# A change to a kernel

A Trainium2 kernel in raw Bass. Each change is traced through the code before it is run; then its result is given, and at the end why.

## The inputs

From the reference program:

~~~python
D_MODEL = 1024
BATCH = 1
SEQ = 256
DEPTH = 2
N_A_LAYERS = DEPTH // 2
N_B_LAYERS = DEPTH - N_A_LAYERS
NORM_EPS = 1e-6
MEM_LEN = 256
MEM_HEADS = 4
MEM_HEAD_DIM = D_MODEL // 8
MEM_WIDTH = MEM_HEADS * MEM_HEAD_DIM
SSD_HEAD_DIM = 64
SSD_INNER = 3 * D_MODEL // 2
SSD_HEADS = SSD_INNER // SSD_HEAD_DIM
SSD_GROUPS = 4
SSD_STATE = 128
CONV_WIDTH = 4
SSD_CHUNK = 128
DT_MIN = 1e-3
DT_MAX = 1e-1
CONV_CH = SSD_INNER + 2 * SSD_GROUPS * SSD_STATE
A_IN_WIDTH = SSD_INNER + CONV_CH + SSD_HEADS + MEM_WIDTH
A_MIX_WIDTH = SSD_INNER + MEM_WIDTH
HEAD_DIM = 64
Q_HEADS = D_MODEL // HEAD_DIM
KV_HEADS = 4
WINDOW = 128
ATTN_BLOCK = 128
ROT_DIM = HEAD_DIM // 4
ROPE_THETA = 500000.0
Q_WIDTH = Q_HEADS * HEAD_DIM
KV_WIDTH = KV_HEADS * HEAD_DIM
B_MIX_WIDTH = Q_WIDTH + MEM_WIDTH
N_EXPERT_GROUPS = 4
EXPERTS_PER_GROUP = 8
N_EXPERTS = N_EXPERT_GROUPS * EXPERTS_PER_GROUP
TOP_K_IN_GROUP = 2
D_EXPERT = D_MODEL // 2
kernel_name = 'yoco_ssd_swa_sink_memory_hmoe'
~~~

The reference program's inputs, by name, type and shape:

~~~text
x: float32 [1, 256, 1024]
mem: float32 [1, 256, 1024]
a_norm_w: float32 [1, 1024]
a_in_w: float32 [1, 1024, 4632]
a_conv_w: float32 [1, 4, 2560]
a_conv_b: float32 [1, 2560]
a_dt_bias: float32 [1, 24]
a_a_log: float32 [1, 24]
a_d_skip: float32 [1, 24]
a_gnorm_w: float32 [1, 1536]
a_out_w: float32 [1, 2048, 1024]
kv_norm_w: float32 [1024]
w_kv: float32 [1024, 512]
b_norm_w: float32 [1, 1024]
b_in_w: float32 [1, 1024, 1536]
b_sinks: float32 [1, 16]
b_out_w: float32 [1, 1536, 1024]
mem_norm_w: float32 [2, 1024]
mem_w_kv: float32 [2, 1024, 1024]
ffn_norm_w: float32 [2, 1024]
router_group_w: float32 [2, 1024, 4]
router_group_b: float32 [2, 4]
router_expert_w: float32 [2, 1024, 32]
router_expert_b: float32 [2, 32]
w_gate: float32 [2, 32, 1024, 512]
w_up: float32 [2, 32, 1024, 512]
w_down: float32 [2, 32, 512, 1024]
final_norm_w: float32 [1024]
~~~

## The kernel

This version passes the check below. Parts that the changes do not touch are left out, as marked.

~~~python
from contextlib import ExitStack
import numpy as np
import concourse.bass as bass
from concourse import mybir
F32 = mybir.dt.float32
I32 = mybir.dt.int32
ALU = mybir.AluOpType
ACT = mybir.ActivationFunctionType
X = mybir.AxisListType.X
P = 128
D = 1024
KD = D // P
SEQ = 256
NT = SEQ // P
EPS = 1e-6
# ... lines 16 to 62 left out
UNITS_OF = units_of()
NU = len(UNITS_OF)
# ... lines 65 to 70 left out
        for half in range(2):
            for what in ("gate", "up"):
                jobs += [("expert", layer, u, what, half, q) for q in range(P // toks)]
        for half in range(2):
# ... lines 75 to 83 left out
        for half in range(2):
# ... lines 85 to 88 left out
    for layer in range(2):
# ... lines 90 to 115 left out
def cut(ap, **sizes):
    (name, size), = sizes.items()
    return ap.rearrange(f"p ({name} z) -> p {name} z", **{name: size})
# ... lines 119 to 122 left out
class Core:
    def __init__(self, nc, ins, out, ctx):
        self.nc, self.ins, self.out, self.ctx = nc, ins, out, ctx
# ... lines 126 to 129 left out
        self.h, self.mkv1, self.memT1 = self.sb("h", NT * D), self.sb("mkv1", GRAN), self.sb("memT1", GRAN)
        self.mkT1, self.mv1 = self.mkv1[:, 0:1024], self.mkv1[:, 1024:2048]
        self.xs = self.sb("xs", NT * D)
        self.work = self.sb("work", WORK)
        self.small = self.sb("small", SMALL)
        self.norm_ss = self.sb("norm_ss", 8)
        self.norm_r = self.sb("norm_r", 8)
# ... lines 137 to 140 left out
        self.most = ctx.enter_context(nc.sbuf_tensor("most", [P, 1], I32))
# ... lines 142 to 146 left out
        self.final_w = self.sem("final_w")
# ... lines 148 to 159 left out
    def sem(self, name):
        return self.ctx.enter_context(self.nc.semaphore(name))
    def sems(self, stage, names):
        for n in names.split():
            if (stage, n) not in self.of_stage:
                self.of_stage[stage, n] = self.sem(f"{stage}_{n}")
        return {n: self.of_stage[stage, n] for n in names.split()}
    def clear(self, eng, *stages):
        for (stage, _), sem in self.of_stage.items():
            if stage in stages:
                eng.sem_clear(sem)
# ... lines 171 to 182 left out
    def wait_job(self, eng, job):
        slot, nth = JOB_AT[job]
        eng.wait_ge(self.w_loaded[slot], 16 * nth)
    def wait_tile(self, eng, n):
        for half in range(2):
            self.wait_job(eng, ("mixer", n, half))
# ... lines 189 to 224 left out
        for half in range(2):
            self.load_mixer_half(sp, n, half)
class Units:
    def __init__(self, core, order, freed, holds=None, first=()):
        self.core, self.freed = core, freed
# ... lines 230 to 236 left out
        free, user, self.of, self.before = [*first, *[b for b in range(NBANK) if b not in first]], {}, {}, {}
# ... lines 238 to 247 left out
    def bank(self, key):
        return self.core.banks[self.of[key]]
# ... lines 250 to 252 left out
    def wait_done(self, eng, key):
        eng.wait_ge(self.core.units_done, self.at[key] + 1)
def transposes(c, pe, out, blocks, last_inc=True):
    for i, block in enumerate(blocks):
        ins = pe.transpose(out[:, i * P:(i + 1) * P], block, c.f("ident"))
# ... lines 258 to 261 left out
        ins = pe.matmul(out[:, t * 256:(t + 1) * 256], cut(qT, h=4)[:, h, t * P:(t + 1) * P], cut(kT, h=4)[:, h, :],
                        start=True, stop=True)
# ... lines 264 to 266 left out
        ins = pe.matmul(out[:, 0:256], cut(v, m=2)[:, m, h * P:(h + 1) * P], cut(pT, m=2)[:, m, :],
                        start=(m == 0), stop=(m == 1))
# ... lines 269 to 276 left out
        ins = pe.matmul(U.bank(("out", q))[:, :], cut(mT, h=4)[:, h, (q // 2) * P:(q // 2) * P + P],
                        c.rows_at(n, h)[:, 512 * (q % 2):512 * (q % 2) + 512], start=(h == 0), stop=False)
    if h == 3:
        ins.then_inc(s["out_tile"], 1)
def out_rows(c, pe, U, s, src, n, tiles, i):
    t, last = i // 2, n + tiles - 1
    def some(t, m, halves):
        c.wait_tile(pe, m)
        for half in halves:
# ... lines 286 to 295 left out
    some(t, last, (i % 2,)).then_inc(c.units_done, 1)
# ... lines 297 to 300 left out
        ins = pe.matmul(out, lhsT(k), rhs(k), start=(k == 0), stop=(k == n - 1))
    ins.then_inc(c.units_done, 1)
class Norm:
    def __init__(self, c, src, at, by_act, by_dve, xs=None):
        self.c, self.src, self.by_act, self.by_dve = c, cut(src, t=NT), by_act, by_dve
        self.xs = cut((c.xs if xs is None else xs)[:, :], t=NT)
        self.ss, self.r = ([v[:, at + t:at + t + 1] for t in range(NT)] for v in (c.norm_ss, c.norm_r))
    def warm(self, act):
        act.activation(self.c.norm_r[:, 6:7], self.c.norm_ss[:, 4:5], ACT.Sqrt)
    def act(self, act, t, steps=3):
        act.activation(self.xs[:, t, :], self.src[:, t, :], ACT.Square, accum_out=self.ss[t]).then_inc(self.by_act, 1)
        act.wait_ge(self.by_dve, steps * t + 1)
        act.activation(self.r[t], self.ss[t], ACT.Sqrt).then_inc(self.by_act, 1)
    def dve(self, dve, t):
        dve.wait_ge(self.by_act, 2 * t + 1)
        dve.tensor_scalar(self.ss[t], self.ss[t], 1.0 / D, EPS, ALU.mult, ALU.add).then_inc(self.by_dve, 1)
        dve.wait_ge(self.by_act, 2 * t + 2)
        dve.reciprocal(self.r[t], self.r[t]).then_inc(self.by_dve, 1)
# ... lines 319 to 321 left out
def copy_h(c, layer, q):
    return c.h[:, 512 * q:512 * q + 512], c.banks[SUMS[layer][q]][:, :]
def norm_T_units(c, pe, out, i, xs=None):
    xs = (c.xs if xs is None else xs)[:, :].rearrange("q (t k p) -> q t k p", t=NT, k=KD)
    transposes(c, pe, out, [xs[:, t, 2 * i + kk, :] for kk in range(2) for t in range(NT)])
class Router:
# ... lines 328 to 333 left out
        self.c, self.U, self.s, self.layer, self.xnT = c, U, s, layer, xnT
        self.ss, self.r = ([v[:, 4 + t:5 + t] for t in range(NT)] for v in (c.norm_ss, c.norm_r))
# ... lines 336 to 343 left out
        return cut(self.xnT, k=KD)[:, 4 * (i % 2):4 * (i % 2) + 4, P * (i // 2):P * (i // 2) + P]
    def pool_weights(self, pool):
        c, w = self.c, self.c.f(f"route_w{self.layer}")
        pool.tensor_tensor(cut(w, k=KD), cut(w, k=KD), spread_last(c.f(f"ffn_rows{self.layer}"), NG + NE), ALU.mult).then_inc(self.s["rw_ready"], 1)
    def act(self, act, key):
        c, U, s = self.c, self.U, self.s
        kind, i = key
        if kind == "x2T" and i % 2 == 0:
            t = i // 2
            U.wait_done(act, key)
            act.activation(self.x2T(i), cut(U.bank(key), k=4), ACT.Copy).then_inc(s["x2T_act"], 1)
            act.wait_ge(s["h_new"], 2 * t + 2)
            h, xs = cut(c.h, t=NT)[:, t, :], cut(c.xs[:, :], t=NT)[:, t, :]
            act.activation(xs, h, ACT.Square, accum_out=self.ss[t]).then_inc(s["n2_act"], 1)
            act.wait_ge(s["n2_dve"], 2 * t + 1)
            act.activation(self.r[t], self.ss[t], ACT.Sqrt).then_inc(s["n2_act"], 1)
            act.wait_ge(s["n2_dve"], 2 * t + 2)
            act.activation(xs.rearrange("q (h k p) -> q h p k", h=2, k=4), h.rearrange("q (h p k) -> q h p k", h=2, k=4), ACT.Copy,
                           scale=self.r[t]).then_inc(s["n2_act"], 1)
# ... lines 363 to 397 left out
    def dve(self, dve, key):
        c, U, s = self.c, self.U, self.s
        kind, i = key
        if kind == "out":
            U.wait_done(dve, key)
            hq = c.h[:, 512 * i:512 * i + 512]
            dve.tensor_tensor(hq, hq, U.bank(key)[:, :], ALU.add).then_inc(s["h_new"], 1)
        elif kind == "x2T" and i % 2:
# ... lines 406 to 409 left out
            dve.tensor_scalar(self.ss[t], self.ss[t], 1.0 / D, EPS, ALU.mult, ALU.add).then_inc(s["n2_dve"], 1)
            dve.wait_ge(s["n2_act"], 3 * t + 2)
            dve.reciprocal(self.r[t], self.r[t]).then_inc(s["n2_dve"], 1)
        elif kind == "router":
            U.wait_done(dve, key)
            dve.wait_ge(s["n2_dve"], 2 * i + 2)
            dve.scalar_tensor_tensor(out=cut(self.lg, t=NT)[:, i, :], in0=U.bank(key)[:, 0:NG + NE], scalar=self.r[i],
                                     in1=c.f(f"route_b{self.layer}"), op0=ALU.mult, op1=ALU.add).then_inc(s["rt_dve"], 1)
# ... lines 418 to 428 left out
        def step(ins, used_next=True):
# ... lines 430 to 441 left out
        step(dve.tensor_reduce(cut(self.m1, t=NT), lg, X, ALU.max), False)
# ... lines 443 to 453 left out
        step(dve.tensor_reduce(cut(self.i_, t=NT), eq, X, ALU.min), False)
# ... lines 455 to 462 left out
        step(dve.tensor_reduce(cut(self.m2, t=NT), l2, X, ALU.max))
        step(dve.tensor_tensor(eq, l2, per_group(self.m2), ALU.is_ge))
        step(dve.tensor_tensor(eq, eq, index8, ALU.mult))
        step(dve.tensor_reduce(cut(self.i_, t=NT), eq, X, ALU.min))
# ... lines 467 to 481 left out
        def step(ins, used_next=True):
# ... lines 483 to 488 left out
        step(dve.tensor_reduce(self.gs, cut(self.ge, t=NT), X, ALU.add))
# ... lines 490 to 493 left out
        step(dve.tensor_tensor(cut(self.w1, t=NT), cut(self.w1, t=NT), spread_last(self.gs, NG), ALU.mult))
# ... lines 495 to 500 left out
def mixer_a(c, block):
# ... lines 502 to 506 left out
    s = c.sems("mixer", names)
# ... lines 508 to 512 left out
    with ctx:
# ... lines 514 to 552 left out
        def freed(kind, i):
# ... lines 554 to 557 left out
            return {"ss": (s["rb_dve"], 1), "dtp": (s["dtp_ev"], 1), "dt": (s["dt_dve"], 1), "conv": (s["conv_dve"], conv_done(i + 1)), "acT": (s["acT_ev"], 1),
# ... lines 559 to 568 left out
        def tile_used(n):
# ... lines 570 to 573 left out
            last = {8: ("q", 3), 9: ("mk", 3), 10: ("mv", 1)}
            if n in last:
                return c.units_done, U.at[last[n]] + 1
# ... lines 577 to 583 left out
        experts = Experts(c, 0)
# ... lines 585 to 634 left out
        def _(act):
            act.wait_ge(ld_first, 16)
            act.activation(c.norm_r[:, 6:7], c.f("ones", 0, 1), ACT.Sqrt)
            for k in range(KD):
                act.wait_ge(ld_xT[min(k // 2, 2)], 16)
                act.activation(cut(xTw, k=KD)[:, k, :], cut(xT, k=KD)[:, k, :], ACT.Copy, scale=c.f("a_norm", k, k + 1)).then_inc(s["xw_ev"], 1)
            act.wait_ge(s["rb_dve"], 1)
            act.activation(rb[:, :], rb[:, :], ACT.Sqrt).then_inc(s["rb_act"], 1)
            for key in order:
# ... lines 644 to 647 left out
                if key in squares_at:
                    act.wait_ge(c.units_done, U.at["st", 3] + 1)
                    for st in squares_at[key]:
# ... lines 651 to 653 left out
                        act.activation(sq[st % 2], cut(zs, t=NT)[:, st // 4, GW * (st % 4):GW * (st % 4) + GW], ACT.Square,
                                       accum_out=gss[:, st:st + 1]).then_inc(s["g_act"], 1)
                if key == ("outm", 1):
                    act.wait_ge(s["g_dve"], 1)
                    act.activation(gss[:, :], gss[:, :], ACT.Sqrt).then_inc(s["g_act"], 1)
# ... lines 659 to 661 left out
                if kind == "dtp":
                    U.wait_done(act, key)
                    act.activation(dtT, bank[:, 0:SEQ], ACT.Copy).then_inc(s["dtp_ev"], 1)
                    act.wait_ge(ld_small, 16)
                elif kind == "acT":
                    U.wait_done(act, key)
                    act.activation(acT, bank[0:NT * SSD_HEADS, 0:P], ACT.Copy).then_inc(s["acT_ev"], 1)
                elif kind == "memT":
# ... lines 670 to 672 left out
                    for kk in range(2):
                        k = 2 * i + kk
                        act.activation(cut(memnT, k=KD)[:, k, :], bank[:, kk * 256:(kk + 1) * 256], ACT.Copy,
                                       scale=c.f("mem_norm0", k, k + 1)).then_inc(s["memT_ev"], 1)
                elif kind == "dt":
                    act.wait_ge(s["dt_dve"], 2)
                    act.activation(t_[:, :], t_[:, :], ACT.Exp, scale=-1.0).then_inc(s["dt_act"], 1)
# ... lines 680 to 686 left out
                elif kind == "xtok":
                    U.wait_done(act, key)
                    act.activation(cut(xtok, t=NT)[:, i // 3, 512 * (i % 3):512 * (i % 3) + 512], bank[:, :], ACT.Copy).then_inc(s["xtok_ev"], 1)
                elif kind == "bt":
                    U.wait_done(act, key)
                    act.activation(bt[:, :], bank[:, :], ACT.Copy).then_inc(s["bt_ev"], 1)
# ... lines 693 to 696 left out
                elif kind == "q":
                    U.wait_done(act, key)
                    act.wait_ge(s["acum_stored"], 16)
                    act.activation(cut(qT, h=4)[:, i, :], bank[:, 0:256], ACT.Copy).then_inc(s["q_ev"], 1)
                elif kind == "mk":
                    U.wait_done(act, key)
                    act.activation(cut(mkT, h=4)[:, i, :], bank[:, 0:256], ACT.Copy).then_inc(s["mk_ev"], 1)
                elif kind == "mv":
                    U.wait_done(act, key)
                    act.activation(cut(mv, m=2)[:, i, :], bank[:, :], ACT.Copy).then_inc(s["mv_ev"], 1)
# ... lines 707 to 709 left out
                elif kind == "st":
                    U.wait_done(act, key)
                    act.activation(cut(state, g=4)[:, i, :], bank[:, 0:GW], ACT.Copy).then_inc(s["st_ev"], 1)
                elif kind == "sc":
                    U.wait_done(act, key)
                    act.wait_ge(s["sm_max"], 2 * i + 2)
                    for t in range(NT):
                        act.activation(cut(ex[i % 2], t=NT)[:, t, :], cut(bank, t=NT)[:, t, :], ACT.Exp, scale=MEM_SCALE,
                                       bias=smc[:, 16 + 2 * i + t:17 + 2 * i + t],
                                       accum_out=smc[:, 32 + 2 * i + t:33 + 2 * i + t]).then_inc(s["sm_act"], 1)
                elif kind == "pT":
                    U.wait_done(act, key)
                    act.activation(pTs, bank[:, :], ACT.Copy).then_inc(s["pt_ev"], 1)
                elif kind == "pv":
                    U.wait_done(act, key)
                    act.activation(cut(mT, h=4)[:, i, :], bank[:, 0:256], ACT.Copy).then_inc(s["pv_ev"], 1)
                elif kind == "yT" and i % 2 == 0:
                    U.wait_done(act, key)
                    for b in range(3):
                        j = 3 * (i % 4) + b
                        act.activation(cut(yT, t=NT)[:, i // 4, j * P:(j + 1) * P], bank[:, b * P:(b + 1) * P], ACT.Copy,
                                       scale=c.f("gnorm", j, j + 1)).then_inc(s["yT_act"], 1)
# ... lines 732 to 765 left out
        def _(pe):
            pe.wait_ge(ld_first, 16)
            for key in pe_order:
# ... lines 769 to 792 left out
                elif kind == "ss":
# ... lines 794 to 883 left out
        def _(dve):
# ... lines 885 to 897 left out
            def norm_x():
                U.wait_done(dve, ("ss", 0))
                dve.tensor_scalar(rb[:, :], U.bank(("ss", 0))[:, 0:SEQ], 1.0 / D, EPS, ALU.mult, ALU.add).then_inc(s["rb_dve"], 1)
                dve.wait_ge(s["rb_act"], 1)
                dve.reciprocal(rb[:, :], rb[:, :]).then_inc(s["rb_dve"], 1)
# ... lines 903 to 913 left out
            for key in order:
# ... lines 915 to 918 left out
                if key == ("outm", 1):
                    step = chain(s["g_dve"])
                    dve.wait_ge(s["g_act"], 8)
                    step(dve.tensor_scalar(gss[:, :], gss[:, :], 1.0 / GW, EPS, ALU.mult, ALU.add))
                    dve.wait_ge(s["g_act"], 9)
                    step(dve.reciprocal(gss[:, :], gss[:, :]))
# ... lines 925 to 930 left out
                if kind == "dt":
# ... lines 932 to 934 left out
                    step(dve.tensor_tensor(cut(dtx, t=NT), cut(bank[:, 0:48], t=NT), spread_mid(c.f("dt_bias"), NT), ALU.add))
                    step(dve.scalar_tensor_tensor(out=t_[:, :], in0=dtx[:, :], scalar=-1.0, in1=dtx[:, :], op0=ALU.mult, op1=ALU.max))
                    dve.wait_ge(s["dt_act"], 2)
                    step(dve.tensor_scalar(s_[:, :], t_[:, :], 2.0, None, ALU.add))
                    step(dve.reciprocal(s_[:, :], s_[:, :]))
# ... lines 940 to 942 left out
                    for q in (13, 11, 9, 7, 5, 3):
                        step(dve.scalar_tensor_tensor(out=t_[:, :], in0=t_[:, :], scalar=1.0 / q, in1=s2[:, :], op0=ALU.add, op1=ALU.mult))
                    step(dve.scalar_tensor_tensor(out=t_[:, :], in0=t_[:, :], scalar=1.0, in1=s_[:, :], op0=ALU.add, op1=ALU.mult))
                    step(dve.tensor_scalar(dt[:, :], dtx[:, :], 0.0, None, ALU.max))
                    step(dve.scalar_tensor_tensor(out=dt[:, :], in0=t_[:, :], scalar=2.0, in1=dt[:, :], op0=ALU.mult, op1=ALU.add))
                    step(dve.scalar_tensor_tensor(out=cut(adt, t=NT), in0=cut(dt, t=NT), scalar=-1.0, in1=spread_mid(ea[:, :], NT),
                                                  op0=ALU.mult, op1=ALU.mult))
                elif kind == "conv":
# ... lines 951 to 960 left out
                    step(dve.tensor_scalar(a, bank[:, 0:SEQ], c.f("conv_w", 4 * i + 3, 4 * i + 4), c.f("conv_b", i, i + 1), ALU.mult, ALU.add))
                    for back in (1, 2, 3):
                        step(dve.scalar_tensor_tensor(out=a[:, back:], in0=bank[:, 0:SEQ - back], scalar=c.f("conv_w", 4 * i + 3 - back, 4 * i + 4 - back),
                                                      in1=a[:, back:], op0=ALU.mult, op1=ALU.add))
# ... lines 965 to 969 left out
                elif kind == "memT":
                    dve.wait_ge(s["memT_ev"], 2 * i + 2)
                    dve.tensor_tensor(cut(c.memT1[:, :], k=KD)[:, 2 * i:2 * i + 2, :], cut(bank[:, :], k=2), spread_last(c.f("mem_norm1", 2 * i, 2 * i + 2), SEQ),
# ... lines 973 to 1000 left out
                elif kind == "pT":
                    step = chain(s["sm_dve"], 2 * i)
                    dve.wait_ge(s["sm_act"], 2 * i + 2)
                    step(dve.reciprocal(smc[:, 48 + 2 * i:50 + 2 * i], smc[:, 32 + 2 * i:34 + 2 * i]))
                    step(dve.tensor_tensor(cut(ex[i % 2], t=NT), cut(ex[i % 2], t=NT), spread_last(smc[:, 48 + 2 * i:50 + 2 * i], 256), ALU.mult))
                elif kind == "yd":
# ... lines 1007 to 1014 left out
                    if ch:
                        y_step(dve.tensor_tensor(yt[:, :], bank[:, 0:GW], yt[:, :], ALU.add))
                        y_step(dve.tensor_tensor(yt[:, :], xd[i % 2][:, :], yt[:, :], ALU.add))
                    else:
                        dve.wait_ge(s["z_ev"], 6)
                        y_step(dve.tensor_tensor(yt[:, :], bank[:, 0:GW], xd[i % 2][:, :], ALU.add))
                    y_step(dve.tensor_tensor(z, z, yt[:, :], ALU.mult))
                elif kind == "yT" and i % 2:
                    U.wait_done(dve, key)
                    at = 3 * (i % 4)
                    dve.tensor_tensor(cut(cut(yT, t=NT)[:, i // 4, at * P:(at + 3) * P], b=3), cut(bank[:, 0:3 * P], b=3),
                                      spread_last(c.f("gnorm", at, at + 3), P), ALU.mult).then_inc(s["yT_dve"], 1)
# ... lines 1027 to 1033 stand in the diff
    ORDERED = 13
    def __init__(self, c, layer):
        self.c, self.layer = c, layer
        self.s, self.o = c.sems("main", self.MAIN), c.sems("over", self.OVER)
        self.side = SIDE if layer == 0 else []
    def allocate(self):
        c, layer = self.c, self.layer
# ... lines 1041 to 1043 left out
        self.sums = [c.banks[i] for i in SUMS[layer]]
        self.b_gate, self.b_up, self.b_gather, self.b_turn = (c.banks[i] for i in range(NBANK) if i not in SUMS[layer])
        self.b_down = [self.b_gate, self.b_up]
    def weights(self, e, what, half):
        w = self.c.ins["w_" + what][self.layer, bass.ds(e, 1)]
# ... lines 1049 to 1055 left out
        _, _, u, what, half, q = job
# ... lines 1057 to 1060 left out
        return cut(self.c.slot(job), j=2)[:, :, 512 * out:512 * out + 512]
    def released(self, job):
        if job[0] == "mem":
            return self.s["side_done"], 2 * job[1] + 2
        _, layer, u, what, half, _ = job
        if what == "down":
            return self.s["down_done"], 2 * u + half + 1
        return self.c.w_used, 4 * (layer * NU + u) + 2 * half + (what == "up") + 1
    def quads(self, eng):
        eng.wait_ge(self.s["ordered"], self.ORDERED)
        loaded = [eng.value_load(self.c.quad_at[0:1, i:i + 1], min_val=0, max_val=QUADS - 1) for i in range(1, QUADS)]
# ... lines 1072 to 1081 left out
        else:
            half, what = (n - 8) // 2, "down"
            dst, loaded = cut(self.over_tile(n), j=2), self.o[f"down{half}_loaded"]
        sp.dma_start(dst, self.weights(p * 2 + q, what, half)).then_inc(loaded, 16)
# ... lines 1086 to 1093 stand in the diff
            eng.wait_ge(self.o["scattered"], OVER_ROUNDS * self.PAIRS + 1)
        eng.nop()
    def block(self, block, router):
        c, layer, s, o = self.c, self.layer, self.s, self.o
        jobs = expert_jobs(layer)
        @block.sync
        def _(sp):
            quad = [0] * QUADS
            for n, job in enumerate(jobs):
                if n < FIRST_JOBS[layer]:
                    continue
                if job == ("expert", layer, 2, "gate", 0, 0):
                    quad, most = self.quads(sp), self.beyond(sp)
# ... lines 1107 to 1112 left out
            for job in jobs:
                if self.in_two(job):
                    sp.dma_start(self.column_half(job, 1), self.job_source(job, quad)[:, :, 512:1024]).then_inc(s["rest_loaded"], 16)
            def body(rnd, p, n):
                sp.wait_ge(o["scattered"], n + 1)
                for i in range(12):
                    self.load_over(sp, p, i)
            if layer == 0:
# ... lines 1121 to 1124 left out
            else:
                final_w = c.ins["final_norm_w"].rearrange("(o n) -> o n", o=1)
                sp.wait_ge(*self.released(JOB_OF[MEMT, max(nth for slot, nth in JOB_OF if slot == MEMT)]))
                sp.dma_start(c.memT1[:, 0:D], final_w.broadcast_to([P, D])).then_inc(c.final_w, 16)
            sp.wait_ge(*self.released(jobs[-1]))
            self.over_rounds(sp, most, body)
        @block.vector
        def _(dve):
# ... lines 1133 to 1138 left out
            def pick(u):
                T = UNITS_OF[u][2]
# ... lines 1141 to 1144 left out
            def gated(u):
                T = UNITS_OF[u][2]
# ... lines 1147 to 1149 left out
            def gathered(half, signal, bank=self.b_gather):
                dve.tensor_tensor(cut(self.xg[:, 512 * half:512 * half + 512], k=4), cut(bank, k=4),
                                  spread_last(c.f(f"ffn_norm{layer}", 4 * half, 4 * half + 4), P), ALU.mult).then_inc(signal, 1)
# ... lines 1153 to 1155 left out
            def rank(ins):
                ranked[0] += 1
                ins.then_inc(s["ordered"], 1)
                dve.wait_ge(s["ordered"], ranked[0])
# ... lines 1160 to 1163 left out
            def rank_quads():
                rank(dve.tensor_reduce(full, cut(c.counts[:, :], q=q), X, ALU.max))
                rank(dve.scalar_tensor_tensor(out=key, in0=full, scalar=16.0, in1=c.f("index8"), op0=ALU.mult, op1=ALU.add))
                rank(dve.tensor_scalar(key[:, 0:1], key[:, 0:1], 1e5, None, ALU.add))
                rank(dve.tensor_tensor(cut(more, i=q), spread_mid(key, q), spread_last(key, q), ALU.is_gt))
                rank(dve.tensor_reduce(place, cut(more, i=q), X, ALU.add))
                rank(dve.tensor_scalar(place, place, -100.0, None, ALU.add))
            def quad_of_place():
                rank(dve.tensor_tensor(cut(hit, r=q), spread_mid(place, q), spread_last(c.f("index8"), q), ALU.is_equal))
                rank(dve.tensor_tensor(cut(hit, r=q), cut(hit, r=q), spread_mid(c.f("index8"), q), ALU.mult))
                rank(dve.tensor_reduce(full, cut(hit, r=q), X, ALU.add))
                rank(dve.tensor_scalar(c.quad_at[:, :], full, 100.0, None, ALU.add))
                rank(dve.tensor_scalar(place, place, WIDE - 100.0, -TOKS / 2, ALU.is_lt, ALU.mult))
                rank(dve.scalar_tensor_tensor(out=cut(rest, q=q), in0=cut(c.counts[:, :], q=q), scalar=-TOKS / 2, in1=spread_last(place, IN_QUAD),
                                              op0=ALU.add, op1=ALU.add))
                rank(dve.tensor_reduce(c.most[:, :], rest, X, ALU.max))
                assert ranked[0] == self.ORDERED
            def beyond_places():
                for t in range(NT):
                    dve.scalar_tensor_tensor(out=cut(cut(c.over[:, :], t=NT)[:, t, :], q=q), in0=cut(cut(c.pos[:, :], t=NT)[:, t, :], q=q), scalar=-TOKS / 2,
                                             in1=spread_last(place, IN_QUAD), op0=ALU.add, op1=ALU.add).then_inc((s["ordered"], o["scattered"])[t], 1)
            def unit(u):
                last = u == NU - 1
                gated(u)
                if not last:
# ... lines 1189 to 1191 left out
                if not last:
# ... lines 1193 to 1195 left out
                dve.tensor_copy(self.y[1][:, :], self.b_down[1][:, :]).then_inc(s["y1_ready"], 1)
                if not last:
# ... lines 1198 to 1205 left out
            router.weigh(dve)
            dve.wait_ge(s["gathered"], 2)
            gathered(1, s["xg_ready"], self.b_turn)
            dve.wait_ge(router.s["rt_dve"], router.GATES)
# ... lines 1210 to 1216 stand in the diff
                    for q in range(2):
                        e = bass.ds(p * 2 + (t * NE + q), 1)
                        at = slice((2 * t + q) * TOKS, (2 * t + q + 1) * TOKS)
                        dve.tensor_scalar(self.pick[:, at], iota, c.over[:, e], None, ALU.is_equal).then_inc(o["pick"], 1)
# ... lines 1221 to 1224 left out
                dve.wait_ge(o["silu_done"], n + 1)
                dve.tensor_tensor(self.hid[:, :].rearrange("q (h j p) -> q h p j", h=2, j=2), by_half(self.silu), by_half(self.b_up), ALU.mult).then_inc(o["hid_ready"], 1)
                dve.wait_ge(o["down_done"], n * 2 + 2)
                dve.tensor_copy(self.y[1][:, :], self.b_down[1][:, :]).then_inc(o["y_ready"], 1)
# ... lines 1229 to 1235 stand in the diff
                if u in self.side:
                    i = self.side.index(u)
                    for part in range(2):
                        act.wait_ge(s["side_done"], 2 * i + part + 1)
                        act.activation((c.mkT1, c.mv1)[i][:, 512 * part:512 * part + 512], (self.b_gather, self.b_turn)[part][:, :],
                                       ACT.Copy).then_inc(s["side_ev"], 1)
                act.wait_ge(*self.released(("expert", layer, u, "up", 1, 0)))
                act.activation(self.silu[:, :], self.b_gate[:, :], ACT.Silu).then_inc(s["silu_done"], 1)
                act.wait_ge(s["turned"], u + 1)
                for half in range(2):
                    act.activation(self.turned[:, 256 * half:256 * half + 256], self.b_turn[:, 256 * half:256 * half + 256],
                                   ACT.Copy).then_inc(s["turned_ready"], 1)
                act.wait_ge(s["gates_turned"], u + 1)
                act.activation(self.gates_T[:, :], self.b_turn[:, 0:SEQ], ACT.Copy).then_inc(s["gates_ready"], 1)
                act.wait_ge(s["out_done"], u + 1)
                act.activation(self.y[0][:, :], self.b_down[0][:, :], ACT.Copy).then_inc(s["y_ready"], 1)
                if u == 0:
                    most = self.beyond(act)
            def body(rnd, p, n):
# ... lines 1255 to 1257 left out
                for half in range(2):
                    act.activation(self.turned[:, 256 * half:256 * half + 256], self.b_turn[:, 256 * half:256 * half + 256],
                                   ACT.Copy).then_inc(o["turned_ready"], 1)
                act.wait_ge(o["down_done"], n * 2 + 2)
# ... lines 1262 to 1270 stand in the diff
            def gather(half, signal, bank=self.b_gather):
                for k in range(4):
                    for t in range(NT):
                        ins = pe.matmul(bank[:, k * P:(k + 1) * P], xs[:, t, 4 * half + k, :], cut(self.pick, t=NT)[:, t, :],
# ... lines 1275 to 1277 left out
                for j in range(4):
                    ins = pe.transpose(self.b_turn[:, j * P:(j + 1) * P], self.hid[:, j * P:(j + 1) * P], c.f("ident"))
                ins.then_inc(signal, 1)
            def turn_gates(signal):
# ... lines 1282 to 1292 stand in the diff
                    for q in range(P // T):
                        at = (4 * half + k) * P + q * T
                        ins = pe.matmul(bank[q * T:(q + 1) * T, :], self.xg[:, at:at + T], cut(tile(q), k=4)[:, k, :],
                                        start=(half == 0 and k == 0), stop=(half == 1 and k == 3))
                return ins
            def down(half, T, tile, outs=(0, 1)):
                for out in outs:
# ... lines 1300 to 1309 left out
            def side(i):
                x = cut(c.memT1[:, :], k=KD)
# ... lines 1312 to 1314 left out
                for part in range(2):
# ... lines 1316 to 1324 left out
                    ins.then_inc(s["side_done"], 1)
            def unit(u):
                T, last = UNITS_OF[u][2], u == NU - 1
# ... lines 1328 to 1330 left out
                for half in range(2):
                    pe.wait_ge(s["xg_ready"], u * 2 + half + 1)
                    for what, bank in (("gate", self.b_gate), ("up", self.b_up)):
                        if last and (half, what) != (0, "gate"):
                            keep_busy(5)
                        for q in range(P // T):
                            c.wait_job(pe, ("expert", layer, u, what, half, q))
                        gate_up(bank, half, T, lambda q: c.slot(("expert", layer, u, what, half, q))).then_inc(c.w_used, 1)
                        if (u, half, what) == (0, 0, "gate"):
                            gather(1, s["gathered"], self.b_turn)
                if u in self.side:
                    pe.wait_ge(s["side_ev"], 2 * self.side.index(u) + 2)
                if not last:
# ... lines 1344 to 1347 left out
                for half in range(2):
# ... lines 1349 to 1352 left out
                    for q in range(P // T):
                        c.wait_job(pe, ("expert", layer, u, "down", half, q))
                    tile = lambda q: c.slot(("expert", layer, u, "down", half, q))
                    if half == 0:
                        down(half, T, tile).then_inc(s["down_done"], 1)
                    else:
                        down(half, T, tile, (0,)).then_inc(s["out_done"], 1)
# ... lines 1360 to 1366 stand in the diff
                    pe.wait_ge(s["xg_ready"], u * 2 + 3)
                    gather(1, s["gathered"])
                    pe.wait_ge(s["y_ready"], u + 1)
# ... lines 1370 to 1378 stand in the diff
            for u in range(NU):
                unit(u)
                if u == 0:
                    most = self.beyond(pe)
            def body(rnd, p, n):
# ... lines 1384 to 1402 left out
                pe.wait_ge(o["gates_ready"], n + 1)
                scatter().then_inc(o["scattered"], 1)
            self.over_rounds(pe, most, body)
# ... lines 1406 to 1412 stand in the diff
    experts.allocate()
    experts.block(block, router)
def mixer_b(c, block):
    names = ("h_dve h_act x_act x_dve xT_ev xk_dve kv_ev kr_dve kT_ev q_ev qr_dve qT_ev qm_ev as_dve as_act "
             "an_dve an_pool aT_ev av_ev sm_max sm_dve sm_act pt_ev pv_ev out_tile " + Router.SEMS)
    s = c.sems("mixer", names)
    with ExitStack() as ctx:
# ... lines 1420 to 1456 left out
        ss, rr = c.norm_ss[:, 0:NT], c.norm_r[:, 0:NT]
        def tile_used(n):
            last = [("q", 2), ("kv", 1), ("q", 3), ("qm", 3)]
            if n - B0 < 4:
                return c.units_done, U.at[last[n - B0]] + 1
# ... lines 1462 to 1467 left out
        def _(sp):
            late_free = [U.at["aT", NA - 1]] * 3 + [U.at["pv", 3], U.at["av", NA - 1], None, U.at["kv", 1], U.at["router", 1], U.at["out", 3]]
            experts = Experts(c, 1)
# ... lines 1471 to 1489 left out
        def _(pool):
            c.clear(pool, "main", "over")
# ... lines 1492 to 1498 left out
        def _(act):
            for q in (1, 3):
                act.activation(*copy_h(c, 0, q), ACT.Copy).then_inc(s["h_act"], 1)
            for key in order:
# ... lines 1503 to 1509 left out
                if kind == "xT":
                    U.wait_done(act, key)
                    for kk in range(2):
                        k = 2 * i + kk
                        act.activation(cut(xnT, k=KD)[:, k, :], bank[:, kk * 256:(kk + 1) * 256], ACT.Copy,
                                       scale=c.f("b_norm", k, k + 1)).then_inc(s["xT_ev"], 1)
                    if i == 3:
                        act.wait_ge(s["h_dve"], 2)
                        act.wait_ge(s["h_act"], 2)
                        for t in range(NT):
                            act.activation(cut(c.xs[:, :], t=NT)[:, t, :], cut(c.h, t=NT)[:, t, :], ACT.Square,
                                           accum_out=ss[:, t:t + 1]).then_inc(s["x_act"], 1)
                        act.wait_ge(s["x_dve"], 1)
                        act.activation(rr, ss, ACT.Sqrt).then_inc(s["x_act"], 1)
                        act.wait_ge(s["x_dve"], 2)
                elif kind == "as":
# ... lines 1526 to 1528 left out
                    for q in range(2):
                        act.activation(ee[i % 4][:, q * w:(q + 1) * w], ee[i % 4][:, q * w:(q + 1) * w], ACT.Exp,
                                       bias=col[:, k + 2 + q:k + 3 + q], accum_out=col[:, k + 4 + q:k + 5 + q]).then_inc(s["as_act"], 1)
                    act.activation(col[:, k + 6:k + 8], col[:, k + 6:k + 8], ACT.Exp).then_inc(s["as_act"], 1)
                elif kind == "sc":
                    U.wait_done(act, key)
                    act.wait_ge(s["sm_max"], 2 * i + 2)
                    for t in range(NT):
                        act.activation(cut(ex[i % 2], t=NT)[:, t, :], cut(bank, t=NT)[:, t, :], ACT.Exp, scale=smc[:, 56 + t:57 + t],
                                       bias=smc[:, 16 + 2 * i + t:17 + 2 * i + t],
                                       accum_out=smc[:, 32 + 2 * i + t:33 + 2 * i + t]).then_inc(s["sm_act"], 1)
                else:
                    U.wait_done(act, key)
                    if kind == "kv":
                        act.activation(cut(vt, t=NT)[:, i, :], bank[:, 256:512], ACT.Copy, scale=rr[:, i:i + 1]).then_inc(s["kv_ev"], 1)
                        act.activation(kd_heads(i, 0), cut(bank[:, 0:256], h=4), ACT.Copy, scale=rr[:, i:i + 1]).then_inc(s["kv_ev"], 1)
                    elif kind == "q":
                        act.activation(qtok[:, 512 * i:512 * i + 512], bank[:, :], ACT.Copy,
                                       scale=rr[:, i // 2:i // 2 + 1]).then_inc(s["q_ev"], 1)
                    elif kind == "kT":
                        act.activation(cut(kT, g=4)[:, :, i * P:(i + 1) * P], cut(bank, g=4), ACT.Copy).then_inc(s["kT_ev"], 1)
                    elif kind == "qT":
                        act.activation(cut(qT, g=8)[:, 4 * (i % 2):4 * (i % 2) + 4, (i // 2) * P:(i // 2) * P + P], cut(bank, g=4),
                                       ACT.Copy).then_inc(s["qT_ev"], 1)
                    elif kind == "qm":
                        act.activation(cut(qmT, h=4)[:, i, :], bank[:, 0:256], ACT.Copy).then_inc(s["qm_ev"], 1)
                    elif kind == "aT":
                        if i >= 2:
                            act.wait_ge(c.units_done, U.at["av", i - 2] + 1)
                        act.activation(aTs[i % 2][:, 0:2 * width(i)], bank[:, 0:2 * width(i)], ACT.Copy).then_inc(s["aT_ev"], 1)
                    elif kind == "av":
                        t, kv, odd = parts[i]
                        r = slice(64 * odd, 64 * odd + 64)
                        act.activation(attT[r, 1024 * t + 256 * kv:1024 * t + 256 * kv + 256], bank[r, 0:256],
                                       ACT.Copy).then_inc(s["av_ev"], 1)
                    elif kind == "pT":
                        act.activation(pTs[:, :], bank[:, :], ACT.Copy).then_inc(s["pt_ev"], 1)
                    elif kind == "pv":
                        act.activation(cut(mT, h=4)[:, i, :], bank[:, 0:256], ACT.Copy).then_inc(s["pv_ev"], 1)
        @block.tensor
        def _(pe):
            def rows(t, i, half):
# ... lines 1571 to 1576 left out
                first, last = ((0, 5), (4, 3))[t]
                for b in range(2):
                    j = 2 * i + b if i < 4 else 2 * (i - 4) + b
                    x = attT[:, 1024 * t + P * j:1024 * t + P * j + P] if i < 4 else cut(mT, h=4)[:, j, t * P:t * P + P]
                    ins = pe.matmul(U.bank(("out", 2 * t + half))[:, :], x, c.rows_at(n, j % 4)[:, 512 * half:512 * half + 512],
                                    start=(i == first and b == 0), stop=(i == last and b == 1))
# ... lines 1583 to 1663 left out
        def _(dve):
# ... lines 1665 to 1671 left out
            def turn(step, x, t, heads):
# ... lines 1673 to 1676 left out
                step(dve.tensor_tensor(x[:, :, 8:16], a[:, :, 8:16], b[:, :, 0:8], ALU.add))
            def inverse(i):
# ... lines 1679 to 1681 left out
                step(dve.tensor_tensor(col[:, k + 8:k + 10], col[:, k + 4:k + 6], col[:, k + 6:k + 8], ALU.add))
                step(dve.reciprocal(col[:, k + 8:k + 10], col[:, k + 8:k + 10]))
            def memory_softmax(i):
                step = chain(s["sm_dve"], 2 * i)
                dve.wait_ge(s["sm_act"], 2 * i + 2)
                step(dve.reciprocal(smc[:, 48 + 2 * i:50 + 2 * i], smc[:, 32 + 2 * i:34 + 2 * i]))
                step(dve.tensor_tensor(cut(ex[i % 2], t=NT), cut(ex[i % 2], t=NT), spread_last(smc[:, 48 + 2 * i:50 + 2 * i], 256), ALU.mult))
            for q in (0, 2):
                dve.tensor_copy(*copy_h(c, 0, q)).then_inc(s["h_dve"], 1)
            for key in order:
# ... lines 1692 to 1698 left out
                if kind == "xT":
# ... lines 1700 to 1702 left out
                    if i == 3:
                        dve.wait_ge(s["x_act"], 2)
                        dve.tensor_scalar(ss, ss, 1.0 / D, EPS, ALU.mult, ALU.add).then_inc(s["x_dve"], 1)
                        dve.wait_ge(s["x_act"], 3)
                        dve.reciprocal(rr, rr).then_inc(s["x_dve"], 1)
# ... lines 1708 to 1719 left out
                elif kind == "as":
# ... lines 1721 to 1734 left out
                    step(dve.scalar_tensor_tensor(out=e, in0=cut(bank[:, 0:2 * w], q=2), scalar=ATT_SCALE, in1=spread_mid(mask, 2),
                                                  op0=ALU.mult, op1=ALU.add))
# ... lines 1737 to 1742 left out
                elif kind == "sc":
                    U.wait_done(dve, key)
                    step = chain(s["sm_max"], 2 * i)
                    if i >= 2:
                        dve.wait_ge(c.units_done, U.at["pT", i - 2] + 1)
                    step(dve.tensor_reduce(smc[:, 2 * i:2 * i + 2], cut(bank, t=NT), X, ALU.max))
# ... lines 1749 to 1790 stand in the diff
        with nc.Block() as block:
            moe(c, 0, block, mixer_a(c, block))
        with nc.Block() as block:
            moe(c, 1, block, mixer_b(c, block))
            final_norm(c, block)
INPUTS = ["x", "mem", "a_in_w", "a_out_w", "w_kv", "b_in_w", "b_out_w", "mem_w_kv", "w_gate", "w_up", "w_down", "final_norm_w"]
def pack_small(v):
# ... lines 1798 to 1834 left out
    dt_w = np.zeros((D, DT_ROWS), np.float32)
# ... lines 1836 to 1839 left out
def kernel(**inputs):
# ... lines 1841 to 1849 left out
    out = nc.dram_tensor("out", (1, SEQ, D), F32, kind="ExternalOutput").ap()
# ... lines 1851 to 1853 left out
~~~

## The check

Each version is built for the chip and then run in the instruction-level simulator with its race detector on. The run must end, and the outputs must be finite and agree with the reference within bounds. A version can fail by a data race, a semaphore race, a deadlock, NaN or inf, wrong values, a read of memory that it has not written, or a refusal by the build. The simulator fills memory that was never written with NaN and refuses most reads of bytes that still belong to an earlier tile. The race detector takes semaphore waits and drains, with what follows from them, as order. Queue order serves between TensorE's matmuls and transposes, except in the row-tile case below; on another engine it does not order a compute instruction's write after an earlier compute instruction's read, whatever the distance. It also counts as data races, when nothing orders them, two engines on one PSUM bank and 32-partition quadrant, reads included; two matmuls from different row tiles of one tiling mode into one bank and quadrant; and two Pool instructions in which different Q7 cores both read or both write the same 16 partitions, the cores being counted from each operand's start partition. A wait on an engine's compute instruction covers its earlier compute instructions. Most reads of SBUF or PSUM bytes last written under another tensor's name are refused, padding included.

## Change 1, to the kernel above

~~~diff
--- before.py
+++ after.py
@@ -1027,7 +1027,7 @@
     return R
 class Experts:
     MAIN = ("pick gated gathered xg_ready silu_done hid_ready turned turned_ready down_done gates_turned gates_ready y_ready "
-            "out_done y1_ready rest_loaded scattered ordered side_done side_ev")
+            "out_done y1_ready rest_loaded half_summed scattered ordered side_done side_ev")
     OVER = ("pick gated gathered xg_ready gu_done silu_done hid_ready turned turned_ready down_done gates_turned gates_ready "
             "y_ready scattered gu0_loaded gu1_loaded down0_loaded down1_loaded")
     PAIRS = NE // 2
@@ -1086,8 +1086,10 @@
     def beyond(self, eng):
         eng.wait_ge(self.s["ordered"], self.ORDERED)
         return eng.value_load(self.c.most[0:1, 0:1], min_val=-SEQ, max_val=SEQ)
-    def over_rounds(self, eng, most, body):
+    def over_rounds(self, eng, most, body, begins=None):
         with eng.If(most > 0):
+            if begins:
+                eng.wait_ge(*begins)
             with eng.Fori(0, OVER_ROUNDS) as rnd:
                 with eng.Fori(0, self.PAIRS) as p:
                     body(rnd, p, rnd * self.PAIRS + p)
@@ -1210,7 +1212,6 @@
             quad, most = self.quads(dve), self.beyond(dve)
             for u in range(NU):
                 unit(u)
-            dve.wait_ge(s["scattered"], 1)
             def body(rnd, p, n):
                 iota = c.small[:, bass.ds(rnd * TOKS + AT["iota"][0], TOKS)]
                 for t in range(NT):
@@ -1229,7 +1230,9 @@
                 dve.wait_ge(o["scattered"], n + 2)
             dve.wait_ge(s["ordered"], self.ORDERED + 1)
             dve.wait_ge(o["scattered"], 1)
-            self.over_rounds(dve, most, body)
+            self.over_rounds(dve, most, body, (s["scattered"], NT))
+            if layer == 0:
+                dve.wait_ge(s["scattered"], NT)
         @block.scalar
         def _(act):
             for u in range(NU):
@@ -1262,9 +1265,10 @@
                 act.activation(self.y[0][:, :], self.b_down[0][:, :], ACT.Copy).then_inc(o["y_ready"], 1)
                 act.wait_ge(o["gates_turned"], n + 1)
                 act.activation(self.gates_T[:, :], self.b_turn[:, 0:SEQ], ACT.Copy).then_inc(o["gates_ready"], 1)
-            self.over_rounds(act, most, body)
+            self.over_rounds(act, most, body, (s["scattered"], NT))
             act.activation(c.norm_r[:, 6:7], c.norm_ss[:, 4:5], ACT.Sqrt)
-            act.wait_ge(s["scattered"], 1)
+            if layer == 0:
+                act.wait_ge(s["scattered"], NT)
         @block.tensor
         def _(pe):
             xs = c.xs[:, :].rearrange("q (t k p) -> q t k p", t=NT, k=KD)
@@ -1282,11 +1286,13 @@
                 for t in range(NT):
                     ins = pe.transpose(self.b_turn[:, t * P:(t + 1) * P], cut(self.gated, t=NT)[:, t, :], c.f("ident"))
                 ins.then_inc(signal, 1)
-            def scatter(outs=(0, 1)):
+            def scatter(outs=(0, 1), each=None):
                 for out in outs:
                     for t in range(NT):
                         ins = pe.matmul(self.sums[2 * t + out][:, :], self.gates_T[:, t * P:(t + 1) * P], self.y[out][:, :],
                                         start=False, stop=True, skip_group_check=True)
+                        if each:
+                            ins.then_inc(each, 1)
                 return ins
             def gate_up(bank, half, T, tile):
                 for k in range(4):
@@ -1360,7 +1366,7 @@
                         if last:
                             pe.wait_ge(s["y_ready"], u + 1)
                             pe.wait_ge(s["gates_ready"], u + 1)
-                            scatter((0,))
+                            scatter((0,)).then_inc(s["half_summed"], 1)
                             pe.wait_ge(s["rest_loaded"], 16 * (P // T))
                         down(half, T, tile, (1,)).then_inc(s["down_done"], 1)
                 if not last:
@@ -1370,9 +1376,7 @@
                     pe.wait_ge(s["gates_ready"], u + 1)
                     scatter((0,))
                 pe.wait_ge(s["y1_ready"], u + 1)
-                ins = scatter((1,))
-                if last:
-                    ins.then_inc(s["scattered"], 1)
+                scatter((1,), s["scattered"] if last else None)
             pe.wait_ge(router.s["n2_act"], 3 * NT)
             pe.wait_ge(s["pick"], 1)
             gather(0, s["gathered"])
@@ -1406,7 +1410,7 @@
         if layer == 0:
             @block.gpsimd
             def _(pool):
-                pool.wait_ge(s["scattered"], 1)
+                pool.wait_ge(s["scattered"], NT)
                 c.clear(pool, "mixer")
 def moe(c, layer, block, router):
     experts = Experts(c, layer)
@@ -1749,42 +1753,52 @@
                     step(dve.tensor_tensor(smc[:, 16 + 2 * i:18 + 2 * i], smc[:, 2 * i:2 * i + 2], smc[:, 58:60], ALU.mult))
     return R
 def final_norm(c, block):
-    s = c.sems("final", "act dve done")
+    s = c.sems("final", "act dve left right")
     stored = [c.sem(f"stored{t}") for t in range(NT)]
-    w, waste = c.memT1[:, 0:D], cut(c.work[:, 0:4 * 512], q=4)
-    ss, r = c.norm_ss, ([c.norm_r[:, t:t + 1] for t in range(NT)])
+    main = c.sems("main", Experts.MAIN)
+    w, scrap, y = c.memT1[:, 0:D], cut(c.memT1[:, D:2 * D], t=NT), cut(c.xs[:, :], t=NT)
+    ss, r = c.norm_ss, c.norm_r[:, 0:NT]
+    def bank(t, half):
+        return copy_h(c, 1, 2 * t + half)[1]
     @block.sync
     def _(sp):
         for t in range(NT):
-            sp.wait_ge(s["done"], 2 * t + 2)
-            sp.dma_start(c.out[0, t * P:(t + 1) * P, :], cut(c.h, t=NT)[:, t, :]).then_inc(stored[t], 16)
+            for half, ready in ((0, s["left"]), (1, s["right"])):
+                sp.wait_ge(ready, t + 1)
+                sp.dma_start(c.out[0, t * P:(t + 1) * P, 512 * half:512 * half + 512],
+                             y[:, t, 512 * half:512 * half + 512]).then_inc(stored[t], 16)
         for t in range(NT):
-            sp.wait_ge(stored[t], 16)
-    summed = c.sems("main", Experts.MAIN)["scattered"]
+            sp.wait_ge(stored[t], 32)
     @block.scalar
     def _(act):
-        act.wait_ge(summed, 1)
+        act.wait_ge(main["half_summed"], 1)
         for t in range(NT):
-            for half in range(2):
-                act.activation(waste[:, 2 * t + half, :], copy_h(c, 1, 2 * t + half)[1], ACT.Square, scale=1.0 / 32,
-                               accum_out=ss[:, 2 * t + half:2 * t + half + 1]).then_inc(s["act"], 1)
-            act.wait_ge(s["dve"], 2 * t + 1)
-            act.activation(r[t], ss[:, 2 * t:2 * t + 1], ACT.Sqrt).then_inc(s["act"], 1)
+            act.activation(y[:, t, 512:1024], bank(t, 0), ACT.Square, scale=1.0 / 32, accum_out=ss[:, t:t + 1]).then_inc(s["act"], 1)
+        act.wait_ge(c.final_w, 16)
+        for t in range(NT):
+            act.wait_ge(main["scattered"], t + 1)
+            act.activation(scrap[:, t, :], bank(t, 1), ACT.Square, scale=1.0 / 32, accum_out=ss[:, NT + t:NT + t + 1]).then_inc(s["act"], 1)
+        act.wait_ge(s["dve"], NT + 2)
+        act.activation(r, ss[:, 0:NT], ACT.Sqrt).then_inc(s["act"], 1)
+        act.wait_ge(s["dve"], NT + 3)
+        for t in range(NT):
+            act.activation(y[:, t, 0:512], y[:, t, 0:512], ACT.Copy, scale=r[:, t:t + 1]).then_inc(s["left"], 1)
     @block.vector
     def _(dve):
-        dve.wait_ge(summed, 1)
+        dve.wait_ge(main["half_summed"], 1)
         dve.wait_ge(c.final_w, 16)
         for t in range(NT):
-            a, b = (ss[:, i:i + 1] for i in (2 * t, 2 * t + 1))
-            dve.wait_ge(s["act"], 3 * t + 2)
-            dve.tensor_scalar(a, a, b, EPS, ALU.add, ALU.add).then_inc(s["dve"], 1)
-            dve.wait_ge(s["act"], 3 * t + 3)
-            dve.reciprocal(r[t], r[t]).then_inc(s["dve"], 1)
-            dve.wait_ge(s["dve"], 2 * t + 2)
-            for half in range(2):
-                to, bank = copy_h(c, 1, 2 * t + half)
-                dve.scalar_tensor_tensor(out=to, in0=bank, scalar=r[t], in1=w[:, 512 * half:512 * half + 512], op0=ALU.mult,
-                                         op1=ALU.mult).then_inc(s["done"], 1)
+            dve.tensor_tensor(y[:, t, 0:512], bank(t, 0), w[:, 0:512], ALU.mult).then_inc(s["dve"], 1)
+        dve.wait_ge(s["act"], 2 * NT)
+        dve.tensor_tensor(ss[:, 0:NT], ss[:, 0:NT], ss[:, NT:2 * NT], ALU.add).then_inc(s["dve"], 1)
+        dve.wait_ge(s["dve"], NT + 1)
+        dve.tensor_scalar(ss[:, 0:NT], ss[:, 0:NT], EPS, None, ALU.add).then_inc(s["dve"], 1)
+        dve.wait_ge(s["act"], 2 * NT + 1)
+        dve.reciprocal(r, r).then_inc(s["dve"], 1)
+        dve.wait_ge(s["dve"], NT + 3)
+        for t in range(NT):
+            dve.scalar_tensor_tensor(out=y[:, t, 512:1024], in0=bank(t, 1), scalar=r[:, t:t + 1], in1=w[:, 512:1024], op0=ALU.mult,
+                                     op1=ALU.mult).then_inc(s["right"], 1)
 def build(nc, ins, out):
     with ExitStack() as ctx:
         c = Core(nc, ins, out, ctx)
~~~

### Trace

1. The hunks, in order.
- `MAIN` gains the semaphore `half_summed`.
- `over_rounds` gains `begins`, a wait placed inside `If(most > 0)`.
- DVE: the unconditional `wait_ge(s["scattered"], 1)` goes. `begins` is `(scattered, NT)`, and a trailing wait for NT exists on layer 0 only.
- ACT: the same `begins`, with the trailing wait on layer 0 only.
- PE `scatter` gains `each`, an increment on every matmul.
- The last unit's `scatter((0,))` increments `half_summed`.
- `scatter((1,))` of the last unit increments `scattered` per token tile, reaching 2.
- Pool waits for `scattered` >= NT before clearing "mixer".
- `final_norm` is rewritten. It uses semaphores `left` and `right`, the output buffer `y` = `c.xs`, and `scrap` = upper half of `memT1`. `ss` uses columns 0..3 and `r` columns 0..1. There are four stores, and `stored[t]` is awaited at 32. ACT and DVE start on `half_summed`.

2. Counts of `scattered` and `half_summed`. With NT = 2, `scatter((1,), s["scattered"])` runs t = 0 and 1, writing `sums[1]` then `sums[3]`, and each matmul adds 1, so the final value is 2. All increments come from PE matmuls, which the Trainium skill (TensorE: Matmul & The Clock Gate) states start and end in program order. So value 1 means `sums[1]` is complete and value 2 means `sums[3]` is complete. `scatter((0,))` returns its t = 1 matmul into `sums[2]`, so `half_summed` = 1 covers `sums[0]` and `sums[2]`. It fires once per layer, under `if last`. Between layers, `c.clear(pool, "main", "over")` runs over every semaphore of stage "main", so `half_summed` returns to 0. Every wait value (NT, t + 1, 1) is reachable, and each is met by exactly one increment.

3. Which bank is `bank(t, half)`? `copy_h(c, 1, q)[1]` is `c.banks[SUMS[layer][q]]`, and `self.sums = [c.banks[i] for i in SUMS[layer]]`. So `bank(0,0)` = `sums[0]`, `bank(1,0)` = `sums[2]`, `bank(0,1)` = `sums[1]`, `bank(1,1)` = `sums[3]`. Each access is `[:, :]`, all 128 partitions, all four quadrants.

4. The ACT stream of `final_norm`, run by hand.
- `act.wait_ge(main["half_summed"], 1)`.
- t = 0: Square reads `sums[0]`, writes `y[:,0,512:1024]` and `ss[:,0]`; `act` = 1.
- t = 1: Square reads `sums[2]`; `act` = 2.
- Wait on `final_w`, then `scattered` >= 1: reads `sums[1]`, `act` = 3. `scattered` >= 2: reads `sums[3]`, `act` = 4.
- Wait `dve` >= 4, Sqrt, `act` = 5. Wait `dve` >= 5, then two scaled copies raise `left` to 1 and 2.

5. The DVE stream, run by hand.
- `dve.wait_ge(main["half_summed"], 1)` and `dve.wait_ge(c.final_w, 16)`.
- t = 0: `dve.tensor_tensor(y[:, t, 0:512], bank(t, 0), w[:, 0:512], ALU.mult)` reads `sums[0]`; `dve` = 1.
- t = 1: reads `sums[2]`; `dve` = 2.
- The first wait on ACT comes only now: `dve.wait_ge(s["act"], 2 * NT)`. Then add (`dve` = 3), wait 3, add EPS (4), wait `act` >= 5, reciprocal (5), wait 5, and two products raise `right`.

The waits interlock without a cycle: `act` 4 needs only PE and the DMA, `dve` 4 needs `act` 4, `act` 5 needs `dve` 4.

6. Does anything order ACT's read of `sums[0]` against DVE's read of `sums[0]`? Before its read, ACT waits only on `half_summed`, a PE signal. Before its read, DVE waits on `half_summed` and `final_w`, a PE signal and a DMA signal. Neither signal follows from the other engine's `final_norm` read. `half_summed` is raised before either read can start. The `final_w` DMA is issued after `sp.wait_ge(*self.released(...))` of an expert job, which is a PE signal from the expert block. ACT's first wait on DVE is `act.wait_ge(s["dve"], NT + 2)`, after all four Squares. DVE's first wait on ACT comes after both products. The old code put `dve.wait_ge(s["act"], 3 * t + 2)` ahead of DVE's bank reads, and that ordering now covers only half 1. The Trainium skill (PSUM — Partial Sum Buffer) states that a ScalarE read and a VectorE read on one bank and quadrant collide, raising an error and returning wrong data. The check counts such a pair as a data race, reads included. So `sums[0]` and `sums[2]` are each read by two engines with no order between them, on every run and for any data.

7. The half 1 banks. ACT reads `sums[1]` and `sums[3]` at `act` 3 and 4. DVE reads them after `dve.wait_ge(s["act"], 2 * NT + 1)`, which covers both reads and, through ACT's waits on `scattered`, PE's writes too. While ACT reads `sums[0]` and `sums[2]`, PE writes `b_down[1]`, `sums[1]` and `sums[3]`, which are other banks. These accesses are ordered or disjoint.

8. The writes into `c.xs`. PE's `gather` reads `xs` in earlier units, under `if not last`, ahead of the `half_summed` matmul in PE order, so that wait covers the main-path reads. ACT's waste in `y[:,t,512:1024]` is overwritten by DVE after `act` >= 5. DVE's `y[:,t,0:512]` (`dve` 1, 2) is rescaled by ACT after `dve` >= 5. The stores wait on `left` or `right` >= t + 1. Two stores add 32 to `stored[t]`, and only the full 32 is awaited. With overflow rounds, `over_rounds` ends in `eng.wait_ge(self.o["scattered"], OVER_ROUNDS * self.PAIRS + 1)`, ahead of `final_norm` on both engines.

9. `scrap` and `norm_ss`. `scrap` is `memT1[:, 1024:2048]`, disjoint from `w` in columns 0..1023. `memT1` serves as a weight slot (`JOB_OF[MEMT, ...]`), and `act.wait_ge(c.final_w, 16)` follows the release of its last job, which closes the write. The size `GRAN` is defined in lines left out; `mkv1[:, 1024:2048]` shows it is at least 2048. `ss` columns 0..3 were also the old columns. The warm-up Sqrt uses `norm_ss[:, 4:5]` and `norm_r[:, 6:7]`, outside them.

10. The removed waits. On layer 1 with `most` <= 0, DVE and ACT leave the expert block without waiting on `scattered`, and the waits of steps 4, 5 and 7 take over. With `most` > 0, `begins` waits for 2 before the bodies rewrite `y` and `gates_T`. On layer 0 the trailing waits for NT keep `copy_h(c, 0, q)` behind the last scatter.

11. Arithmetic and operands. Scale 1/32 squared is 1/1024 = 1/D. The add gives `ss0 + ss2` for t = 0 and `ss1 + ss3` for t = 1, each tile's two halves. Left is bank × w × r and right is bank × r × w. Each DVE instruction takes one PSUM input and writes fp32 to SBUF. One semaphore name is added, net, in each of two stages. The printed lines show no illegal operand.

12. Weighing. The values, counts and waits close everywhere except step 6. There, ACT's Square and DVE's `tensor_tensor` both read `sums[0]`, then `sums[2]`, released by the same `half_summed` signal with no semaphore between the engines. The lack of order is present on every schedule and does not depend on the inputs. The run is expected to stop on a data race, a PSUM bank conflict between two readers in `final_norm`.

Verdict before the run: it fails with a data race (chance of passing: 3 in 100).

### Result

The version failed with a data race.

~~~text
PsumBankConflict: PSUM bank conflict (core 0): DVE READ(bank1) and the earlier Activation READ(bank1) both use PSUM bank 1, partitions 0-31, and nothing orders them: the earlier instruction is Activation instruction #402 and engine DVE is only synchronized with Activation instructions through #400.
Prior Instruction I-9556 : ACT Activation wait:S[main_half_summed]>=1 out=[dt.float32@xs_set+512:[[2048, 128], [1, 512]], dt.float32@norm_ss_set:[[8, 128], [1, 1]]] in=[dt.float32@bank1_set:[[512, 128], [1, 512]], 0, 0.03125, 0] func=ActivationFunctionType.Square  update:S[final_act]++1
Current Instruction I-9572 : DVE TensorTensor wait:S[final_w]>=16 out=[dt.float32@xs_set:[[2048, 128], [1, 512]]] in=[dt.float32@bank1_set:[[512, 128], [1, 512]], dt.float32@memT1_set:[[2048, 128], [1, 512]]] op=AluOpType.mult  update:S[final_dve]++1
~~~

## Trying a fix

Step 6 found this: I-9556 (ACT #402, the Square) and I-9572 (the DVE product) both read bank1, with DVE synchronized only through #400. DVE needs each Square's count before its product; `s["act"]` carries it. The same wait mends the second half-0 bank.

~~~diff
--- before.py
+++ after.py
@@ -1789,4 +1789,5 @@
         dve.wait_ge(c.final_w, 16)
         for t in range(NT):
+            dve.wait_ge(s["act"], t + 1)
             dve.tensor_tensor(y[:, t, 0:512], bank(t, 0), w[:, 0:512], ALU.mult).then_inc(s["dve"], 1)
         dve.wait_ge(s["act"], 2 * NT)
~~~

Count t + 1 of `s["act"]` arrives when the Square on `bank(t, 0)` completes, so each product follows the other reader of its bank. ACT's four Squares need no DVE signal, so no cycle forms, and the later counts keep their values. The remaining risk is a second fault hidden behind the first, likely in the reuse of `c.xs` or `memT1` through left-out lines; steps 8 and 9 make that small. Chance of passing: 89 in 100.

The patched version passed the check.

The run confirms that the added wait closes the reported pair; it has not been run on a chip. The patch cures the fault: each product now follows the Square on its bank. It gives up only the unordered overlap on the two half-0 banks and no part of the change. ACT waiting for `s["dve"]` at t + 1 before each half-0 Square would serve too. The four Squares and the start on `half_summed` stay.

## Why change 1 failed

The rule is in the check and in the Trainium skill (PSUM — Partial Sum Buffer): two engines may not access one bank and quadrant unordered, reads included. Before the change, `dve.wait_ge(s["act"], 3 * t + 2)` protected these reads. On a chip the fault does harm whenever the reads overlap: a collision raises `PSUM_COLLISION` and mostly returns wrong data to colliding readers (not run here).

The trace in hindsight. The verdict before the run was right, and step 6 decided it. The second pair it named, on `sums[2]`, lies past the first report; the added wait closes it at value 2. Two details are off, without effect on the verdict. Step 11's "Each DVE instruction takes one PSUM input" is false: the add, the EPS step and the reciprocal read SBUF only, so the true statement is at most one. Step 8 places `gather` only under `if not last`, but one `gather` is printed before the unit loop and one under `(u, half, what) == (0, 0, "gate")`; both also precede the `half_summed` matmul in PE order. Step 8's cover of `gather` and step 9's use of `JOB_OF[MEMT, ...]` and `GRAN` rested partly on left-out lines. The message's `memT1_set:[[2048, 128], ...]` confirms a row of 2048. The patched version keeps the accesses of steps 7 to 10 and adds only the `act` wait, so its pass settles them for the simulator on these inputs; whether the `most > 0` path ran is not shown.

To carry over. When a change lets two engines reach the same PSUM bank and 32-partition quadrant, check that something orders each such pair of accesses, such as a semaphore wait in either direction or a chain of waits through a third engine; a common start signal does not, and two reads need the order too.
